# A change to a kernel

A Trainium2 kernel in Tile for eight cores. Each change is traced through the code before it is run; then its result is given, and at the end why.

## The inputs

From the reference program:

~~~python
D_MODEL = 1024
BATCH = 1
SEQ = 512
DEPTH = 2
DIFF_HEADS = 4
DIFF_HEAD_DIM = 64
DIFF_WIDTH = DIFF_HEADS * 2 * DIFF_HEAD_DIM
SB_HEADS = 8
SB_HEAD_DIM = 64
SB_WIDTH = SB_HEADS * SB_HEAD_DIM
IN_COLS = 3 * DIFF_WIDTH + 3 * SB_WIDTH + 2 * D_MODEL
FFN_HIDDEN = -(-(8 * D_MODEL) // (3 * 256)) * 256
Q_BLOCK = 128
ROPE_THETA = 10000.0
NORM_EPS = 1e-6
kernel_name = "hybrid_diffattn_stickbreaking_gated"
_drawn_inputs = setup_float32
def setup_float32(seed: int = 0) -> dict:
    key = jax.random.key(0)
    ks = jax.random.split(key, 14)
    f32 = jnp.float32
    nrm = lambda k, shape, scale: jax.random.normal(k, shape, f32) * scale
    return {
        "x": nrm(ks[0], (BATCH, SEQ, D_MODEL), 1.0),
        "norm_attn": 1.0 + nrm(ks[1], (DEPTH, D_MODEL), 0.02),
        "w_in": nrm(ks[2], (DEPTH, D_MODEL, IN_COLS), D_MODEL ** -0.5),
        "b_gate": nrm(ks[3], (DEPTH, 2 * D_MODEL), 0.02),
        "diff_lambda": nrm(ks[4], (DEPTH, 4, DIFF_HEAD_DIM), 0.1),
        "diff_subln": 1.0 + nrm(ks[5], (DEPTH, 2 * DIFF_HEAD_DIM), 0.02),
        "w_o_diff": nrm(ks[6], (DEPTH, DIFF_WIDTH, D_MODEL), DIFF_WIDTH ** -0.5),
        "w_o_sb": nrm(ks[7], (DEPTH, SB_WIDTH, D_MODEL), SB_WIDTH ** -0.5),
        "w_out": nrm(ks[8], (DEPTH, D_MODEL, D_MODEL), D_MODEL ** -0.5),
        "norm_ffn": 1.0 + nrm(ks[9], (DEPTH, D_MODEL), 0.02),
        "w_ffn_in": nrm(ks[10], (DEPTH, D_MODEL, 2 * FFN_HIDDEN), D_MODEL ** -0.5),
        "w_ffn_out": nrm(ks[11], (DEPTH, FFN_HIDDEN, D_MODEL), FFN_HIDDEN ** -0.5),
        "norm_final": 1.0 + nrm(ks[12], (D_MODEL,), 0.02),
    }
def setup_float32(seed=0):
    import zlib
    import numpy as np
    out = dict(_drawn_inputs(seed))
    spreads = {}
    factors = {'b_gate': 8.0, 'diff_subln': 4.787, 'norm_ffn': 2.958, 'norm_final': 2.889}
    for name, (base, spread) in spreads.items():
        noise = np.random.default_rng([zlib.crc32(name.encode()), seed]).standard_normal(out[name].shape)
        drawn = base * np.exp(spread * noise) if base else spread * noise
        out[name] = __import__('jax').numpy.asarray(drawn.astype(out[name].dtype))
    for name, factor in factors.items():
        out[name] = (out[name] * factor).astype(out[name].dtype)
    return out
def setup_inputs():
    return {k: jnp.asarray(v).astype(jnp.bfloat16) for k, v in setup_float32(0).items()}
~~~

## The kernel

This version passes the check below. Parts that the changes do not touch are left out, as marked.

~~~python
import math
import ml_dtypes
import numpy as np
import concourse.bass as bass
from concourse import mybir
BF = mybir.dt.bfloat16
F32 = mybir.dt.float32
F16 = mybir.dt.float16
ALU = mybir.AluOpType
ACT = mybir.ActivationFunctionType
AX = mybir.AxisListType
P = 128
S = 512
D = 1024
T = 64
HID = 352
EPS = 1e-6
NEG = -1.0e30
KT = ((0, 128), (128, 128), (256, 96))
LE, SP, SL = "natural_log_exp_and_others", "softplus", "silu_and_others"
def input_shard_spec():
    ax = ("core_a", "core_b", "hbm")
    return {"x": (None, ax, None), "w_ffn_out": (None, ax, None), "b_gate": (None, ax)}
def _constants():
    r = np.arange(P)
    ident = np.eye(P)
    mq = np.where(r[None, :] > r[:, None], NEG, 0.0)
    mks = np.where(r[:, None] >= r[None, :], NEG, 0.0)
    nu = np.where(r[:, None] >= r[None, :], -1.0, 0.0)
    rot = np.zeros((P, P))
    for b in (0, 64):
        for m in range(32):
            rot[b + m + 32, b + m] = -1.0
            rot[b + m, b + m + 32] = 1.0
    return np.concatenate([ident, mq, mks, nu, rot], 1).astype(ml_dtypes.bfloat16)
def _rope():
    inv = 10000.0 ** (-np.arange(0, 64, 2, dtype=np.float64) / 64.0)
    ang = np.arange(S)[None, :] * inv[np.arange(64) % 32][:, None]
    return np.stack([np.cos(ang), np.sin(ang)], 1).astype(np.float16)
def _parity():
    t = np.zeros((8, P, 2), np.float32)
    for c in range(8):
        t[c, :, c % 2] = 1.0
    return t
def kernel(tc, ins, outs):
# ... lines 46 to 53 left out
    NOSYNC = mybir.DependencyInfo(mybir.DependencyClass.NoSync, mybir.DependencyReason.DATA)
    SYNC = mybir.DependencyInfo(mybir.DependencyClass.Sync, mybir.DependencyReason.DATA)
# ... lines 56 to 62 left out
    ):
        def bank(name, dtype=F32):
            return psp.tile([P, 512 if dtype == F32 else 1024], dtype, name=name, tag="bank")
        def table(name):
            nc.scalar.preload_act_table_set(name)
        lut = nc.scalar.activation
        pe = nc.tensor.matmul
        def pm(out_, lhsT, rhs, start=False):
            pe(out_, lhsT, rhs, start=start, stop=True, skip_group_check=True)
        order = tc.manual_schedule(engines={mybir.EngineType.PE, mybir.EngineType.Activation, mybir.EngineType.DVE, mybir.EngineType.Pool})
        def flat(ap):
            return ap.rearrange("p a b -> p (a b)")
        x_tok = cst.tile([T, D], BF, name="x_tok")
        nc.sync.dma_start(out=x_tok[:], in_=ins["x"][0])
        ident_t = cst.tile([P, P], BF, name="ident_t")
        nc.scalar.dma_start(out=ident_t[:], in_=c_id[:])
        cc_t = cst.tile([P, 4, P], BF, name="cc_t")
        nc.scalar.dma_start(out=cc_t[:].rearrange("p a b -> p (a b)"), in_=c_const[:])
        rows_a = cst.tile([16, P], BF, name="rows_a")
        nc.scalar.dma_start(out=rows_a[:], in_=ins["norm_attn"].rearrange("l (k p) -> (l k) p", p=P))
        table(LE)
        IDENT = ident_t[:]
        MQ, MKS, NU, ROT = (cc_t[:, i, :] for i in range(4))
        fill_t = cst.tile([P, 4, P], BF, name="fill_t")
        ONES, MEAN, NONES, MDV = (fill_t[:, i, :] for i in range(4))
        warm = cst.tile([P, S], BF, name="warm")
# ... lines 89 to 91 left out
        epsc = cst.tile([P, 1], F32, name="epsc")
        onec = cst.tile([P, 1], F32, name="onec")
        onef = cst.tile([1, P], F32, name="onef")
        kzs = act.tile([P, S], BF, name="kzs")
        kzd = act.tile([P, S], BF, name="kzd")
# ... lines 97 to 101 left out
        vd = act.tile([P, 4, 129], BF, name="vd")
        nc.vector.memset(vd[:, :, 128:129], 1.0)
        def warm_up(n):
            ps = bank("warm_ps")
            for _ in range(n):
                pm(ps[:], warm[:, 0:P], warm[:], True)
        chain = []
        def bulk(dst, src, after=None, depth=4):
            d = nc.sync.dma_start(out=dst, in_=src)
            if after is not None:
                tc.add_manual_dep(d.ins, after.ins.name, SYNC, reason="load order")
            if len(chain) >= depth:
                tc.add_manual_dep(d.ins, chain[-depth].ins.name, SYNC, reason="load order")
            chain.append(d)
            return d
        def win_views(l):
            src = ins["w_in"][l].rearrange("(k p) c -> p k c", p=P)
            return src, src.rearrange("p k (b c) -> p k b c", b=10)
        def load_win_qk(l, after=None, depth=4):
            w = wts.tile([P, 8, 448], BF, name="win")
            src, v10 = win_views(l)
            for d, b in ((128, 3), (192, 4), (0, 0), (64, 1)):
                bulk(w[:, :, d:d + 64], v10[:, :, b, bass.ds(pid * 64, 64)], after, depth)
            return w
        def load_win_v(l, w, after=None):
            src, v10 = win_views(l)
            for h in range(2):
                bulk(w[:, 4 * h:4 * h + 4, 256:384], v10[:, 4 * h:4 * h + 4, 2, bass.ds((pid // 2) * 128, 128)], after)
            bulk(w[:, :, 384:448], v10[:, :, 5, bass.ds(pid * 64, 64)])
        def load_win_g(l):
            src, v10 = win_views(l)
            g = wts.tile([P, 8, 256], BF, name="wing")
            for h in range(2):
                bulk(g[:, 4 * h:4 * h + 4, :], src[:, 4 * h:4 * h + 4, bass.ds(3072 + pid * 256, 256)])
            return g
        def small(dst, src):
            d = nc.sync.dma_start(out=dst, in_=src)
            tc.add_manual_dep(d.ins, chain[-1].ins.name, NOSYNC, reason="load order")
        def load_mat(nm, l, tag, n, after=None, depth=4):
            t = wo_t[tag]
            v = ins[nm][l].rearrange("(k p) c -> p k c", p=P)
            for h in sorted(range(n), key=lambda h: h % 2 if n == 8 else h):
                bulk(t[:, h, :], v[:, h, :], after, depth)
            return t
        def load_ffn(l, h0=0, h1=4, after=None):
            if h0 == 0:
                W[l]["ffi"] = wts.tile([P, 8, 2, HID], BF, name="wfi")
            a = W[l]["ffi"]
            v = ins["w_ffn_in"][l].rearrange("(k p) (b c) -> p k b c", p=P, b=2)
            for h in range(h0, h1):
                for b in range(2):
                    bulk(a[:, 2 * h:2 * h + 2, b, :], v[:, 2 * h:2 * h + 2, b, bass.ds(pid * HID, HID)], after)
        def load_wfo(l, after=None):
            b = wts.tile([P, 3, D], BF, name="wfo")
            w = ins["w_ffn_out"][l]
            for t, (c0, cn) in enumerate(KT):
                bulk(b[0:cn, t, :], w[c0:c0 + cn, :], after)
            return b
        W = [dict(), dict()]
        W[0]["in"] = load_win_qk(0, None, 8)
        hr_all = rcv.tile([P, 2, 4, 2, 8, T], BF, name="hr")
        hrt = [hr_all[:, i] for i in range(2)]
        hr = [[t[:, q] for q in range(4)] for t in hrt] * 2
        wo_all = wts.tile([P, 8, D], BF, name="woa")
        wo_t = {"wos": wo_all[:, 0:4], "wod": wo_all[:, 4:8], "wout": wts.tile([P, 8, D], BF, name="wout")}
        rr = [rcv.tile([P, 8, T], F32, name=f"rr{i}") for i in range(4)]
        rs = [[rcv.tile([P, 8, 2, T], BF, name=f"rs_{q}") for q in range(4)]] * 2
        gr = [[rcv.tile([P, 8, T], BF, name=f"gr{l}_{g}") for g in range(2)] for l in range(2)]
        osr = [rcv.tile([P, 8, T], BF, name=f"osr{l}") for l in range(2)]
        odr = [rcv.tile([P, 8, T], BF, name=f"odr{l}") for l in range(2)]
        yr = rcv.tile([P, 8, D], BF, name="yr")
        shared = [t[:] for g in rs[0:1] + gr for t in g] + [t[:] for t in rr + osr + odr + [hr_all, yr, wo_all, wo_t["wout"]]]
        with tc.collective(replica_groups=[list(range(8))], shared_outs=shared, sems=48) as cc, order:
            sem_i = [0]
            def exchange(dst, src, **kw):
                s = cc.sems[sem_i[0]]
                sem_i[0] += 1
                inc = cc.remote_dma_broadcast_einops(dst, src, remote_sem=s, **kw)
                cc.wait_inc(s, inc, acquire=[dst])
            def to_tokens(dst, src):
                exchange(dst, src[:].rearrange("p (s f) -> p s f", s=8), rearrange="R p S f -> S p R f")
            class Gather:
                def __init__(self, i, gcol):
                    self.i, self.g = i, gcol
                    self.h = tmp.tile([P, 8, T], BF, name="h", bufs=2)
                    self.sq = tmp.tile([P, 8, T], BF, name="sq")
                def send_one(self, j):
                    exchange(hr[self.i][j // 2][:, j % 2:j % 2 + 1], self.h[:, j:j + 1, :], repeat="R p c f -> S p c R f")
                def send(self, q):
                    exchange(hr[self.i][q], self.h[:, 2 * q:2 * q + 2, :], repeat="R p c f -> S p c R f")
                def square(self, x, j0, n):
                    lut(self.sq[:, j0:j0 + n, :], x[:, j0:j0 + n, :], ACT.Square)
                def stats(self, j0, n):
                    if j0 == 0:
                        self.ps = bank("nrm")
                    for j in range(j0, j0 + n):
                        pm(self.ps[:, 0:T], MEAN, self.sq[:, j, :], j == 0)
                def finish(self):
                    t_ = tmp.tile([P, T], F32, name="lnr")
                    r = tmp.tile([P, T], F32, name="rstd")
                    lut(t_[:], self.ps[:, 0:T], ACT.Ln, bias=epsc[:])
                    i_ = lut(r[:], t_[:], ACT.Exp, scale=-0.5)
                    exchange(rr[self.i][:], r[:], repeat="R p f -> S p R f")
                    return i_
            def gain(x, gcol, nm):
                g = tmp.tile([P, 8, T], F32, name=nm)
                nc.gpsimd.tensor_tensor(g[:], x[:], gcol.unsqueeze(2).broadcast_to([P, 8, T]), ALU.mult)
                return g
            cols = cst.tile([P, 46], F32, name="cols")
            pc = bank("pcol", BF)
            xt = act.tile([P, 8, T], F32, name="xt0")
# ... lines 213 to 218 left out
            G = Gather(0, cols[:, 0:8])
            for q in range(4):
                last_h = nc.vector.tensor_tensor(G.h[:, 2 * q:2 * q + 2, :], xp[:, 2 * q * T:(2 * q + 2) * T].rearrange("p (a b) -> p a b", a=2), cols[:, 2 * q:2 * q + 2].unsqueeze(2).broadcast_to([P, 2, T]), ALU.mult)
                G.send(q)
            lut(flat(G.sq[:]), xp[:, 0:512], ACT.Square)
            warm_up(4)
            G.stats(0, 8)
            nc.vector.tensor_copy(flat(xt[:]), xp[:, 0:512])
            got = G.finish()
            rope = cst.tile([P, 2, S], F16, name="rope")
            rows_b = cst.tile([26, P], BF, name="rows_b")
            lamr = cst.tile([1, 2, 4, 64], BF, name="lamr")
            par = cst.tile([P, 2], F32, name="par")
            rows2 = cst.tile([4, P], BF, name="rows2")
# ... lines 233 to 240 left out
            class Proj:
                def __init__(self, l):
                    self.l = l
                    self.sb, self.df = bank("ps_sb"), bank("ps_df")
                def piece(self, q):
                    w = W[self.l]["in"]
                    ks = (2 * q, 2 * q + 1)
                    sides = ((self.sb, 128), (self.df, 0))
                    for k, (ps, c) in [(k, s_) for s_ in sides for k in ks] if q == 3 else [(k, s_) for k in ks for s_ in sides]:
                        pe(ps[:], w[:, k, c:c + 128], hr[2 * self.l][q][:, k % 2], start=k == 0, stop=k == 7)
            subln = cst.tile([P, 2], F32, name="subln")
            nbias = cst.tile([P, 4], F32, name="nbias")
            lamc = cst.tile([P, 2], F32, name="lamc")
            sums = cst.tile([1, 4], F32, name="sums")
            esum = cst.tile([1, 4], F32, name="esum")
            nlam = cst.tile([1, 2], F32, name="nlam")
            lam_init = [0.8 - 0.6 * math.exp(-0.3 * l) for l in range(2)]
            prod = cst.tile([1, 2, 2, 64], F32, name="prod")
            def parameters(step, spare=None):
                if step == 0:
                    pm(spare[:, 384:410], rows_b[:], IDENT[0:26, 0:26])
                    pm(spare[:, 410:414], rows2[:], IDENT[0:4, 0:4])
                    nc.vector.tensor_copy(cols[:, 16:46], spare[:, 384:414])
                    nc.gpsimd.tensor_scalar(nbias[:], cols[:, 42:46], -1.0, None, ALU.mult)
                    for l in range(2):
                        nc.gpsimd.tensor_scalar(subln[:, l:l + 1], cols[:, 40 + l:41 + l], 1.0 - lam_init[l], None, ALU.mult)
                    nc.gpsimd.tensor_tensor(prod[:], lamr[:, :, 0::2, :], lamr[:, :, 1::2, :], ALU.mult)
                elif step == 1:
                    nc.vector.tensor_reduce(sums[:], prod[:].rearrange("o l a d -> o (l a) d"), AX.X, ALU.add)
                elif step == 2:
                    lut(esum[:], sums[:], ACT.Exp)
                    for l in range(2):
                        nc.vector.scalar_tensor_tensor(nlam[:, l:l + 1], esum[:, 2 * l + 1:2 * l + 2], -lam_init[l], esum[:, 2 * l:2 * l + 1], ALU.add, ALU.subtract)
                else:
                    lp = bank("lamp")
                    pe(lp[:, 0:2], onef[:], nlam[:], start=True, stop=True)
                    nc.vector.tensor_copy(lamc[:], lp[:, 0:2])
            table(SP)
            for dst, src in (
                (rows_b[0:16, :], ins["norm_ffn"].rearrange("l (k p) -> (l k) p", p=P)),
                (rows_b[16:24, :], ins["norm_final"].rearrange("(k p) -> k p", p=P)),
                (rows_b[24:26, :], ins["diff_subln"][:, :]),
                (rows2[:], ins["b_gate"].rearrange("l (b p) -> (l b) p", p=P)),
                (lamr[:], ins["diff_lambda"][:, :, :].unsqueeze(0)),
            ):
                nc.scalar.dma_start(out=dst, in_=src)
# ... lines 287 to 289 left out
            for l in range(2):
                w = W[l]["in"]
                hq = hr[2 * l]
                ra = flat(rr[2 * l][:])
                vs = tmp.tile([P, 4, 2, 64], BF, name="vs")
                rtok = tmp.tile([P, 4], F32, name="rtok")
                rpar = tmp.tile([P, 4, 2], F32, name="rpar")
                vb = {}
                def v_mm(t, k0=0, k1=8):
                    h, u = t // 2, t % 2
                    if u == 0 and k0 == 0:
                        vb[h] = bank(f"v{h}")
                    for k in range(k0, k1):
                        pm(vb[h][:, u * 192:u * 192 + 192], flat(hq[k // 2][:, k % 2, 2 * t:2 * t + 2, :]), w[:, k, 256:448], u == 0 and k == 0)
                def v_sb(h):
                    v3 = vb[h][:, 0:384].rearrange("p (t c) -> p t c", t=2)
                    t = slice(2 * h, 2 * h + 2)
                    nc.vector.tensor_tensor(vs[:, t], v3[:, :, 128:192].unsqueeze(2).broadcast_to([P, 2, 2, 64]), rpar[:, t].unsqueeze(3).broadcast_to([P, 2, 2, 64]), ALU.mult)
                def v_df(h):
                    v3 = vb[h][:, 0:384].rearrange("p (t c) -> p t c", t=2)
                    t = slice(2 * h, 2 * h + 2)
                    nc.vector.tensor_tensor(vd[:, t, 0:128], v3[:, :, 0:128], rtok[:, t].unsqueeze(2).broadcast_to([P, 2, P]), ALU.mult)
                qs = tmp.tile([P, S], BF, name="qs")
                nc.vector.tensor_tensor(qs[:], pj.sb[:], ra, ALU.mult)
                nc.vector.tensor_scalar(kzs[0:64, :], qs[64:128, :], 0.125, None, ALU.mult)
                qk = tmp.tile([P, S], BF, name="qk")
# ... lines 316 to 319 left out
                rdiag = tmp.tile([P, 4, P], F32, name="rdiag")
                nc.gpsimd.tensor_tensor(rdiag[:], ra.rearrange("p (a b) -> p a b", a=4), IDENT.unsqueeze(1).broadcast_to([P, 4, P]), ALU.mult)
                if l == 0:
                    nc.gpsimd.tensor_copy(rope[64:128], rope[0:64])
                zb = [bank("z0"), bank("z1"), bank("z2")]
                z = [zb[0][:, 0:512], zb[1][:, 0:384], zb[2][:, 0:256], zb[2][:, 256:384]]
                sp = []
                def z_mm(j):
                    n = S - P * j
                    pm(z[j], kzs[:, P * j:P * j + P], qs[:, P * j:S], j < 3)
                    pm(z[j][:, 0:P], IDENT, MKS)
                def z_sp(j):
                    s_ = tmp.tile([P, S - P * j], BF, name=f"sp{j}")
                    lut(s_[:], z[j], ACT.Softplus)
                    sp.append(s_)
                z_mm(0)
# ... lines 336 to 343 left out
                z_sp(3)
                table(LE)
                t1 = tmp.tile([P, S], BF, name="t1")
                nc.vector.tensor_tensor(t1[:], qk[:], rope[:, 0, :], ALU.mult)
                t2 = tmp.tile([P, S], BF, name="t2")
                nc.vector.tensor_tensor(t2[:], ps_rot[:], rope[:, 1, :], ALU.mult)
                dq = tmp.tile([P, S], BF, name="dq")
                nc.vector.tensor_tensor(dq[:], t1[:], t2[:], ALU.add)
                nc.vector.tensor_scalar(kzd[0:64, :], dq[64:128, :], 0.125, None, ALU.mult)
                if l == 0:
                    v_mm(0)
                else:
                    v_mm(1, 5, 8)
                nc.vector.tensor_reduce(rtok[:], rdiag[:], AX.X, ALU.add)
                nc.gpsimd.tensor_tensor(rpar[:], rtok[:].unsqueeze(2).broadcast_to([P, 4, 2]), par[:].unsqueeze(1).broadcast_to([P, 4, 2]), ALU.mult)
                sb_ = [bank("s3"), bank("s2"), bank("s1")]
                s = [sb_[2][:, 256:384], sb_[2][:, 0:256], sb_[1][:, 0:384], sb_[0][:, 0:512]]
                mx = tmp.tile([P, 4], F32, name="mx")
                def s_mm(i):
                    n = P * (i + 1)
                    pm(s[i], dq[:, P * i:P * i + P], kzd[:, 0:n], i > 0)
                    pm(s[i][:, P * i:n], IDENT, MQ)
                def u_mm(j):
                    n = S - P * j
                    pm(z[j], NU, sp[j][:])
                    for i in range(j + 1, 4):
                        pm(z[j][:, P * (i - j):n], NONES, sp[i][:])
                at = []
                def u_exp(j):
                    a_ = tmp.tile([P, S - P * j], BF, name=f"at{j}")
                    lut(a_[:], z[j], ACT.Exp)
                    at.append(a_)
                p_ = [None] * 4
                pt = [None] * 4
                ptb = {}
                def p_max(i):
                    nc.vector.reduce_max(mx[:, i:i + 1], s[i], AX.X, negate=True)
                def p_exp(i):
                    p_[i] = tmp.tile([P, P * (i + 1)], BF, name=f"p{i}")
                    lut(p_[i][:], s[i], ACT.Exp, bias=mx[:, i:i + 1])
                def p_turn(i):
                    if i % 2:
                        ptb[i // 2] = bank("ptb", BF)
                    c = 512 * (1 - i % 2)
                    for j in range(i + 1):
                        nc.tensor.transpose(ptb[i // 2][:, c + P * j:c + P * j + P], p_[i][:, P * j:P * j + P], IDENT)
                    pt[i] = tmp.tile([P, P * (i + 1)], BF, name=f"sp{3 - i}")
                def p_copy(i, eng):
                    c = 512 * (1 - i % 2)
                    eng(pt[i][:], ptb[i // 2][:, c:c + P * (i + 1)])
# ... lines 394 to 434 left out
                gp = [tmp.tile([P, S], F32, name=f"gp{g}") for g in range(2)]
                gt = [tmp.tile([P, S], BF, name=f"gt{g}") for g in range(2)]
                def gate_mm(g, u, k0=0, k1=8):
                    if k0 == 0:
                        gps[g, u] = bank(f"g{g}{u}")
                    for k in range(k0, k1):
                        pe(gps[g, u][:, 0:256], wg[:, k, 128 * g:128 * g + 128], hq[k // 2][:, k % 2, 4 * u:4 * u + 4, :].rearrange("p a b -> p (a b)"), start=k == 0, stop=k == 7)
                def gate_ev(g, u):
                    c = slice(256 * u, 256 * u + 256)
                    nc.vector.tensor_tensor(gp[g][:, c], gps[g, u][:, 0:256], ra[:, c], ALU.mult)
                cs = [slice(0, 256), slice(256, 512), slice(0, 512)]
                def gate_exp(g, u):
                    lut(gp[g][:, cs[u]], gp[g][:, cs[u]], ACT.Exp, bias=nbias[:, 2 * l + g:2 * l + g + 1], scale=-1.0)
                def gate_ln(g, u):
                    lut(gp[g][:, cs[u]], gp[g][:, cs[u]], ACT.Ln, bias=onec[:])
                def gate_out(g):
                    return lut(gt[g][:], gp[g][:], ACT.Exp, scale=-1.0)
                rl = tmp.tile([P, 4], F32, name="rl")
                ot = tmp.tile([P, 4, P], BF, name="ot")
                def o_norm(h, act_engine):
                    nc.vector.reciprocal(rl[:, 2 * h:2 * h + 2], pob[h][:, 128:258:129])
                    for u in range(2):
                        i = 2 * h + u
                        if act_engine:
                            nc.scalar.mul(ot[:, i, :], pob[h][:, u * 129:u * 129 + 128], rl[:, i:i + 1])
                        else:
                            nc.vector.tensor_scalar(ot[:, i, :], pob[h][:, u * 129:u * 129 + 128], rl[:, i:i + 1], None, ALU.mult)
                pob = [bank("po_d0"), bank("po_d1")]
                def po_mm(i):
                    for j in range(i + 1):
                        pm(pob[i // 2][:, (i % 2) * 129:(i % 2) * 129 + 129], pt[i][:, P * j:P * j + P], vd[:, j, :], i % 2 == 1 and j == 0)
                gate_mm(0, 0, 0, 2)
                po_mm(3)
# ... lines 468 to 475 left out
                for j in range(4):
                    pm(po[:, P * j:S], flat(vs[:, j]), at[j][:], j == 0)
                od = tmp.tile([P, S], BF, name="od")
                gate_mm(0, 0, 2, 5)
                pot = [bank("pot0", BF), bank("pot1", BF)]
                for i in (2, 3, 0, 1):
                    nc.tensor.transpose(pot[i // 2][:, (i % 2) * P:(i % 2 + 1) * P], ot[:, i, :], IDENT)
                nc.scalar.copy(od[:, 256:512], pot[1][:, 0:256])
                nc.vector.tensor_copy(od[:, 0:256], pot[0][:, 0:256])
# ... lines 485 to 487 left out
                osb = tmp.tile([P, S], BF, name="osb")
# ... lines 489 to 503 left out
                dd = tmp.tile([P, 4 * T], BF, name="dd")
                dsq = tmp.tile([P, 4 * T], BF, name="dsq")
                psq = bank("psq")
                lnd = tmp.tile([P, 4 * T], F32, name="lnd")
                dr = tmp.tile([P, 4 * T], F32, name="dr")
                dn = tmp.tile([P, 4 * T], BF, name="dn")
# ... lines 510 to 512 left out
                def half_mm(ps, wt, mv, g):
                    for jj in range(4):
                        j = 2 * jj + g
                        for k in range(4):
                            pm(ps[g][:, jj * T:(jj + 1) * T], wt[:, k, j * P:(j + 1) * P], mv[:, k, :], jj == 0 and k == 0)
                nc.vector.scalar_tensor_tensor(dd[:].rearrange("p (a b) -> p a b", a=4), odr[l][:, 1::2, :], lamc[:, l:l + 1], odr[l][:, 0::2, :], ALU.mult, ALU.add)
                nc.vector.tensor_tensor(dsq[:], dd[:], dd[:], ALU.mult)
                pe(psq[:, 0:4 * T], MDV, dsq[:], start=True, stop=True)
                gate_mm(1, 1, 4, 8)
                gate_ev(1, 0)
                lut(lnd[:], psq[:, 0:4 * T], ACT.Ln, bias=epsc[:])
                lut(dr[:], lnd[:], ACT.Exp, scale=-0.5)
                gate_out(0)
                to_tokens(gr[l][0][:], gt[0])
                ob = tmp.tile([P, 4, T], BF, name="ob")
                nc.vector.tensor_tensor(ob[:], osr[l][:, 0::2, :], osr[l][:, 1::2, :], ALU.add)
                gate_ev(1, 1)
                nc.vector.scalar_tensor_tensor(dn[:], dd[:], subln[:, l:l + 1], dr[:], ALU.mult, ALU.mult)
# ... lines 531 to 538 left out
                m1 = [tmp.tile([P, 4, T], BF, name=f"m1{g}") for g in range(2)]
                m2 = [tmp.tile([P, 4, T], BF, name=f"m2{g}") for g in range(2)]
                ms = [tmp.tile([P, 4, T], BF, name=f"ms{g}") for g in range(2)]
                def gated(dst, ps, g, c):
                    nc.vector.tensor_tensor(dst[g][:], ps[g][:, 0:4 * T].rearrange("p (a b) -> p a b", a=4), gr[l][g][:, c:c + 4, :], ALU.mult)
# ... lines 544 to 547 left out
                gated(m2, psd, 0, 0)
                nc.vector.tensor_tensor(ms[0][:], m1[0][:], m2[0][:], ALU.add)
                odd = tmp.tile([P, S], BF, name="t1")
                for ps_, c in ((pso, 0), (psd, 1)):
                    nc.vector.tensor_copy(odd[:, 256 * c:256 * c + 256], ps_[1][:, 0:4 * T])
                for m_, c in ((m1, 0), (m2, 1)):
                    nc.vector.tensor_tensor(m_[1][:], odd[:, 256 * c:256 * c + 256].rearrange("p (a b) -> p a b", a=4), gr[l][1][:, 4 - 4 * c:8 - 4 * c, :], ALU.mult)
                nc.vector.tensor_tensor(ms[1][:], m1[1][:], m2[1][:], ALU.add)
                psx = [bank(f"psx{q}") for q in range(4)]
                psx_0 = bank("psx_0")
                xps = [psx_0[:, 0:T]] + [psx[j // 2][:, (j % 2) * T:(j % 2 + 1) * T] for j in range(1, 8)]
                x1 = act.tile([P, 8, T], F32, name=f"x1_{l}")
                G = Gather(2 * l + 1, cols[:, 16 + 8 * l:24 + 8 * l])
                def x_mm(js, mt, g):
                    for kk in range(4):
                        for j in js:
                            pm(xps[j], wout[:, 2 * kk + g, j * P:(j + 1) * P], mt[g][:, kk, :], (j % 2 == 0 or j == 1) and kk == 0 and g == 0 and mt is not m2)
                for q in range(4):
                    for mt in (m1, m2) if q == 0 else (ms,):
                        x_mm((2 * q, 2 * q + 1), mt, 0)
                for q in range(4):
                    if q == 0:
                        for j in (0, 1):
                            x_mm((j,), m1, 1)
                            x_mm((j,), m2, 1)
                    else:
                        x_mm((2 * q, 2 * q + 1), ms, 1)
                    for j in (2 * q, 2 * q + 1):
                        last_h = nc.vector.scalar_tensor_tensor(G.h[:, j, :], xps[j], cols[:, 16 + 8 * l + j:17 + 8 * l + j], xtg[:, j, :], ALU.mult, ALU.add)
                        if q == 0:
                            G.send_one(j)
                    if q:
                        G.send(q)
                for q in range(4):
                    if q == 0:
                        for j in (0, 1):
                            nc.vector.tensor_tensor(x1[:, j, :], xps[j], xt[:, j, :], ALU.add)
                    else:
                        nc.vector.tensor_tensor(flat(x1[:, 2 * q:2 * q + 2, :]), psx[q][:, 0:2 * T], flat(xt[:, 2 * q:2 * q + 2, :]), ALU.add)
                    if q % 2:
                        G.square(x1, 2 * q - 2, 4)
                gcol = cols[:, 8:16] if l == 0 else cols[:, 32:40]
                wfi = W[l]["ffi"]
                fq = hr[2 * l + 1]
                raf = flat(rr[2 * l + 1][:])
                am = tmp.tile([P, 3, S], BF, name="am")
                pg = [bank(f"fg{t}") for t in range(2)]
                pu = [bank(f"fu{t}") for t in range(2)]
                pw = [bank(f"fw{h}") for h in range(2)]
                def f_mm(t, k):
                    c0, cn = KT[t]
                    mv = fq[k // 2][:, k % 2]
                    a_ = pe(pg[t][0:cn, :], wfi[:, k, 0, c0:c0 + cn], mv, start=k == 0, stop=k == 7)
                    pe(pu[t][0:cn, :], wfi[:, k, 1, c0:c0 + cn], mv, start=k == 0, stop=k == 7)
                    return a_
                def f_act(t):
                    c0, cn = KT[t]
                    gg = tmp.tile([P, S], F32, name="gg", bufs=2)
                    nc.vector.tensor_tensor(gg[0:cn, :], pg[t][0:cn, :], raf[0:cn, :], ALU.mult)
                    sg = tmp.tile([P, S], BF, name="sg", bufs=2)
                    lut(sg[0:cn, :], gg[0:cn, :], ACT.Silu)
                    uu = tmp.tile([P, S], BF, name="uu", bufs=2)
                    nc.vector.tensor_tensor(uu[0:cn, :], pu[t][0:cn, :], raf[0:cn, :], ALU.mult)
                    nc.vector.tensor_tensor(am[0:cn, t, :], sg[0:cn, :], uu[0:cn, :], ALU.mult)
                ft = tmp.tile([P, 4], F32, name="ftok")
                def w_mm(tt):
                    o_ = pw[tt // 2][:, (tt % 2) * 192:(tt % 2) * 192 + 192].rearrange("p (b c) -> p b c", b=2)
                    for k in range(8):
                        pm(o_, flat(fq[k // 2][:, k % 2, 2 * tt:2 * tt + 2, :]), wfi[:, k, :, 256:HID], tt % 2 == 0 and k == 0)
                def w_act():
                    sg = tmp.tile([P, S], BF, name="sg", bufs=2)
                    aw = tmp.tile([P, S], BF, name="uu", bufs=2)
                    for tt in range(4):
                        c = (tt % 2) * 192
                        o_ = slice(96 * tt, 96 * tt + 96)
                        lut(sg[:, o_], pw[tt // 2][:, c:c + 96], ACT.Silu, scale=ft[:, tt:tt + 1])
                    for tt in range(4):
                        c = (tt % 2) * 192
                        o_ = slice(96 * tt, 96 * tt + 96)
                        nc.vector.scalar_tensor_tensor(aw[:, o_], pw[tt // 2][:, c + 96:c + 192], ft[:, tt:tt + 1], sg[:, o_], ALU.mult, ALU.mult)
                    return aw
                def w_tr(aw):
                    pt_ = bank("fwt", BF)
                    for tt in range(4):
                        nc.tensor.transpose(pt_[0:96, tt * P:(tt + 1) * P], aw[:, 96 * tt:96 * tt + 96], IDENT)
                    nc.vector.tensor_copy(am[0:96, 2, :], pt_[0:96, 0:S])
                f_mm(0, 0)
                f_mm(0, 1)
                f_mm(0, 2)
                G.stats(0, 8)
                got = G.finish()
                if l == 0:
                    x1g = gain(x1, gcol, "x1g")
                    W[1]["in"] = load_win_qk(1, last_h)
                    wfo = load_wfo(0)
                    load_win_v(1, W[1]["in"])
                    W[1]["g"] = load_win_g(1)
                    W[1]["os"] = load_mat("w_o_sb", 1, "wos", 4)
                else:
                    wfo = load_wfo(1, last_h)
                table(SL)
                for k in range(3, 8):
                    f_mm(0, k)
                rdiag = tmp.tile([P, 4, P], F32, name="rdiag")
                nc.gpsimd.tensor_tensor(rdiag[:], raf.rearrange("p (a b) -> p a b", a=4), IDENT.unsqueeze(1).broadcast_to([P, 4, P]), ALU.mult)
                f_act(0)
                nc.vector.tensor_reduce(ft[:], rdiag[:], AX.X, ALU.add)
                for tt in range(4):
                    w_mm(tt)
                aw = w_act()
                for k in range(6):
                    f_mm(1, k)
                w_tr(aw)
                for k in (6, 7):
                    f_mm(1, k)
                f_act(1)
                table(LE)
                if l == 1:
                    break
                x2 = act.tile([P, 8, T], F32, name=f"x2_{l}")
                G = Gather(2, gcol)
                yg = G.h
                def fo_mm(j, ps, ts):
                    for t in ts:
                        c0, cn = KT[t]
                        pe(ps[:], wfo[0:cn, t, j * P:(j + 1) * P], am[0:cn, t, :], start=t == 0, stop=t == 1)
                def rs_mm(q, c0=0, cn=2):
                    ps = bank(f"rs{q}{c0}")
                    for r in range(8):
                        pe(ps[:, 0:cn * T], IDENT, flat(rs[l][q][:, r, c0:c0 + cn]), start=r == 0, stop=r == 7)
                    return ps
                def rs_out(q, ps, c0=0, cn=2):
                    for c in range(cn):
                        j = 2 * q + c0 + c
                        nc.vector.scalar_tensor_tensor(yg[:, j, :], ps[:, c * T:(c + 1) * T], gcol[:, j:j + 1], x1g[:, j, :], ALU.mult, ALU.add)
                    if cn == 2:
                        G.send(q)
                    else:
                        G.send_one(j)
                    js = slice(2 * q + c0, 2 * q + c0 + cn)
                    nc.vector.tensor_tensor(flat(x2[:, js, :]), ps[:, 0:cn * T], flat(x1[:, js, :]), ALU.add)
                    G.square(x2, 2 * q + c0, cn)
                pf = [None] * 8
                for j in range(4):
                    pf[j] = bank(f"fo{j}")
                    fo_mm(j, pf[j], (0, 2))
                def fo_pair(q):
                    fo = tmp.tile([P, 2, S], BF, name="fo", bufs=3)
                    for jj in range(2):
                        j = 2 * q + jj
                        if pf[j] is None:
                            pf[j] = bank(f"fo{j}")
                            fo_mm(j, pf[j], (0, 2, 1))
                        else:
                            fo_mm(j, pf[j], (1,))
                        if jj == 0:
                            nc.scalar.copy(fo[:, jj, :], pf[j][:])
                        else:
                            nc.vector.tensor_copy(fo[:, jj, :], pf[j][:])
                        if q == 3:
                            exchange(rs[l][q][:, :, jj:jj + 1], fo[:, jj:jj + 1].rearrange("p c (s f) -> p c s f", s=8), rearrange="R p c S f -> S p R c f")
                    if q < 3:
                        exchange(rs[l][q][:], fo[:].rearrange("p c (s f) -> p c s f", s=8), rearrange="R p c S f -> S p R c f")
# ... lines 711 to 721 left out
                pj.piece(0)
                r3 = rs_mm(3, 0, 1)
                rs_out(3, r3, 0, 1)
                r3 = rs_mm(3, 1, 1)
                rs_out(3, r3, 1, 1)
                G.stats(0, 6)
                pj.piece(1)
                G.stats(6, 2)
                got = G.finish()
                W[1]["od"] = load_mat("w_o_diff", 1, "wod", 4, got)
                W[1]["out"] = load_mat("w_out", 1, "wout", 8)
                load_ffn(1)
                table(SP)
                pj.piece(2)
                pj.piece(3)
                xt = x2
            U = T // 4
            am_u = am[:].rearrange("p t (r u f) -> p t u r f", r=8, u=4)
            out_u = out[0].rearrange("(r u f) d -> u f r d", r=8, u=4)
            ydst = [W[1]["out"][0:U], yr[0:U], wo_all[0:U], hr_all[0:U].rearrange("p a b c d e -> p (a b c d e)").rearrange("p (r f) -> p r f", r=8)]
            fb = {}
            cuts = [[(0, 4), (4, 4)]] * 3 + [[(0, 4), (4, 2), (6, 2)]]
            def fu_mm(u, ts, part=slice(0, 3)):
                for i, (j0, jn) in list(enumerate(cuts[u]))[part]:
                    if (u, i) not in fb:
                        fb[u, i] = bank(f"fz{u}{i}")
                    for jj in range(jn):
                        j = j0 + jj
                        for t in ts:
                            c0, cn = KT[t]
                            pm(fb[u, i][:, jj * P:(jj + 1) * P].rearrange("p (r f) -> p r f", r=8), wfo[0:cn, t, j * P:(j + 1) * P], am_u[0:cn, t, u], jj == 0 and t == 0)
            def fu_send(u):
                fo = tmp.tile([P, 8, 8, U], BF, name="fo", bufs=3)
                for i, (j0, jn) in enumerate(cuts[u]):
                    dst = fo[:, :, j0:j0 + jn, :].rearrange("p s j f -> p j s f")
                    src = fb[u, i][:, 0:jn * P].rearrange("p (j s f) -> p j s f", j=jn, s=8)
                    if i == 1:
                        nc.vector.tensor_copy(dst, src)
                    else:
                        nc.scalar.copy(dst, src)
                exchange(rs[1][u][:].rearrange("p r c f -> p r (c f)"), fo[:].rearrange("p s j f -> p s (j f)"), rearrange="R p S f -> S p R f")
            ysq, yg = {}, {}
            def y_sum(u):
                ps = bank(f"ru{u}")
                for r in range(8):
                    pe(ps[:, 0:P], IDENT, flat(rs[1][u][:, r]), start=r == 0, stop=r == 7)
                x2 = tmp.tile([P, 8, U], F32, name="x2u", bufs=4)
                nc.vector.tensor_tensor(x2[:], ps[:, 0:P].rearrange("p (j f) -> p j f", j=8), x1[:, :, u * U:(u + 1) * U], ALU.add)
                yg[u] = tmp.tile([P, 8, U], BF, name="ygu", bufs=4)
                nc.vector.tensor_tensor(yg[u][:], x2[:], gcol.unsqueeze(2).broadcast_to([P, 8, U]), ALU.mult)
                ysq[u] = tmp.tile([P, 8, U], BF, name="ysu", bufs=4)
                lut(ysq[u][:], x2[:], ACT.Square)
            yt, psr, rt = {}, {}, {}
            def y_sq(u):
                psr[u] = bank("psr")
                for j in range(8):
                    pm(psr[u][0:U, 0:1], ysq[u][:, j, :], MEAN[:, 0:1], j == 0)
            def y_tr(u):
                yt[u] = [bank("yta", BF), bank("ytb", BF)]
                for h, j0, j1 in ((0, 0, 3), (1, 3, 8)):
                    for j in range(j0, j1):
                        nc.tensor.transpose(yt[u][h][0:U, (j - j0) * P:(j - j0 + 1) * P], yg[u][:, j, :], IDENT)
            def y_stat(u):
                rl = tmp.tile([U, 1], F32, name="rlu", bufs=4)
                rt[u] = tmp.tile([U, 1], F32, name="rtu", bufs=4)
                lut(rl[:], psr[u][0:U, 0:1], ACT.Ln, bias=epsc[0:U, :])
                lut(rt[u][:], rl[:], ACT.Exp, scale=-0.5)
            def y_fin(u):
                ytok = tmp.tile([U, D], BF, name="ytok", bufs=4)
                done = nc.scalar.mul(ytok[:, 0:384], yt[u][0][0:U, 0:384], rt[u][:])
                nc.vector.tensor_scalar(ytok[:, 384:D], yt[u][1][0:U, 0:640], rt[u][:], None, ALU.mult)
                if u == 3:
                    for half, eng in ((slice(384, D), nc.sync), (slice(0, 384), nc.scalar)):
                        exchange(ydst[u][:, :, half], ytok[:, half], repeat="R p f -> S p R f")
                        if half.start:
                            for v in (1, 2):
                                d = nc.sync.dma_start(out=out_u[v], in_=ydst[v])
                                tc.add_manual_dep(d.ins, done.ins.name, SYNC, reason="store order")
                        eng.dma_start(out=out_u[u][:, :, half], in_=ydst[u][:, :, half])
                else:
                    exchange(ydst[u], ytok[:], repeat="R p f -> S p R f")
                    if u == 0:
                        nc.sync.dma_start(out=out_u[u], in_=ydst[u])
            fu_mm(0, (0, 2))
            fu_mm(1, (0, 2))
            fu_mm(0, (1,))
            fu_send(0)
            fu_mm(1, (1,))
            fu_send(1)
            fu_mm(2, (0, 2, 1))
            fu_send(2)
            y_sum(0)
            fu_mm(3, (0, 2, 1), slice(0, 1))
            y_sum(1)
            fu_mm(3, (0, 2, 1), slice(1, 3))
            fu_send(3)
            y_sq(0)
            y_tr(0)
            y_stat(0)
            y_fin(0)
            y_sq(1)
            y_stat(1)
            y_tr(1)
            y_fin(1)
            y_sum(2)
            y_sum(3)
            y_sq(2)
            y_stat(2)
            y_tr(2)
            y_fin(2)
            y_sq(3)
            y_stat(3)
            y_tr(3)
            y_fin(3)
~~~

## The check

Each version is built for the chip and then run in the instruction-level simulator with its race detector on. The run must end, and the outputs must be finite and agree with the reference within bounds. A version can fail by a data race, a semaphore race, a deadlock, NaN or inf, wrong values, a read of memory that it has not written, or a refusal by the build. The simulator fills memory that was never written with NaN and refuses most reads of bytes that still belong to an earlier tile. Tile gives a tile its slot at its first write; tiles of one tag take their slots in the order in which the code first writes them, while other ready work may be reordered; a deadlock over slots is found when the kernel is built. The race detector takes semaphore waits and drains, with what follows from them, as order. Queue order serves between TensorE's matmuls and transposes, except in the row-tile case below; on another engine it does not order a compute instruction's write after an earlier compute instruction's read, whatever the distance. It also counts as data races, when nothing orders them, two engines on one PSUM bank and 32-partition quadrant, reads included; two matmuls from different row tiles of one tiling mode into one bank and quadrant; and two Pool instructions in which different Q7 cores both read or both write the same 16 partitions, the cores being counted from each operand's start partition. A wait on an engine's compute instruction covers its earlier compute instructions. Most reads of SBUF or PSUM bytes last written under another tensor's name are refused, padding included.

## Change 1, to the kernel above

~~~diff
--- before.py
+++ after.py
@@ -591,6 +591,8 @@
                 fq = hr[2 * l + 1]
                 raf = flat(rr[2 * l + 1][:])
                 am = tmp.tile([P, 3, S], BF, name="am")
+                if l == 1:
+                    break
                 pg = [bank(f"fg{t}") for t in range(2)]
                 pu = [bank(f"fu{t}") for t in range(2)]
                 pw = [bank(f"fw{h}") for h in range(2)]
@@ -643,8 +645,6 @@
                     load_win_v(1, W[1]["in"])
                     W[1]["g"] = load_win_g(1)
                     W[1]["os"] = load_mat("w_o_sb", 1, "wos", 4)
-                else:
-                    wfo = load_wfo(1, last_h)
                 table(SL)
                 for k in range(3, 8):
                     f_mm(0, k)
@@ -662,8 +662,6 @@
                     f_mm(1, k)
                 f_act(1)
                 table(LE)
-                if l == 1:
-                    break
                 x2 = act.tile([P, 8, T], F32, name=f"x2_{l}")
                 G = Gather(2, gcol)
                 yg = G.h
@@ -735,8 +733,51 @@
                 pj.piece(2)
                 pj.piece(3)
                 xt = x2
+            H = T // 2
+            rr3 = rr[3][:]
+            ft = tmp.tile([P, 4], F32, name="ftok")
+            rdiag = tmp.tile([P, 4, P], F32, name="rdiag")
+            hb, wb = {}, {}
+            def h_mm(h, t, k):
+                if k == 0:
+                    hb[h, t] = bank(f"h{h}{t}")
+                c0 = KT[t][0]
+                for b in range(2):
+                    pm(hb[h, t][:, 256 * b:256 * b + 256].rearrange("p (r f) -> p r f", r=8), wfi[:, k, b, c0:c0 + P], fq[k // 2][:, k % 2, :, H * h:H * h + H], k == 0 and b == 0)
+            def h_act(h, t):
+                r3 = rr3[:, :, H * h:H * h + H]
+                gg = tmp.tile([P, S], F32, name="gg", bufs=2)
+                v8 = lambda x: x.rearrange("p (r f) -> p r f", r=8)
+                nc.vector.tensor_tensor(v8(gg[:, 0:256]), v8(hb[h, t][:, 0:256]), r3, ALU.mult)
+                sg = tmp.tile([P, S], BF, name="sg", bufs=2)
+                lut(sg[:, 0:256], gg[:, 0:256], ACT.Silu)
+                uu = tmp.tile([P, S], BF, name="uu", bufs=2)
+                nc.vector.tensor_tensor(v8(uu[:, 0:256]), v8(hb[h, t][:, 256:512]), r3, ALU.mult)
+                nc.vector.tensor_tensor(am[:, t, 256 * h:256 * h + 256], sg[:, 0:256], uu[:, 0:256], ALU.mult)
+            def hw_diag(h):
+                nc.gpsimd.tensor_tensor(rdiag[:, 2 * h:2 * h + 2].rearrange("p b (r f) -> p b r f", r=4), rr3[:, :, H * h:H * h + H].rearrange("p (b r) f -> p b r f", b=2), IDENT.rearrange("p (r f) -> p r f", r=4).unsqueeze(1).broadcast_to([P, 2, 4, H]), ALU.mult)
+            def hw_mm(h):
+                wb[h] = bank(f"hw{h}")
+                for b in range(2):
+                    o_ = wb[h][:, 192 * b:192 * b + 192].rearrange("p (b c) -> p b c", b=2)
+                    for k in range(8):
+                        pm(o_, fq[k // 2][:, k % 2, 4 * b:4 * b + 4, H * h:H * h + H], wfi[:, k, :, 256:HID], b == 0 and k == 0)
+            def hw_act(h):
+                sg = tmp.tile([P, S], BF, name="sg", bufs=2)
+                aw = tmp.tile([P, S], BF, name="uu", bufs=2)
+                nc.vector.tensor_reduce(ft[:, 2 * h:2 * h + 2], rdiag[:, 2 * h:2 * h + 2], AX.X, ALU.add)
+                for b in range(2):
+                    lut(sg[:, 96 * b:96 * b + 96], wb[h][:, 192 * b:192 * b + 96], ACT.Silu, scale=ft[:, 2 * h + b:2 * h + b + 1])
+                for b in range(2):
+                    nc.vector.scalar_tensor_tensor(aw[:, 96 * b:96 * b + 96], wb[h][:, 192 * b + 96:192 * b + 192], ft[:, 2 * h + b:2 * h + b + 1], sg[:, 96 * b:96 * b + 96], ALU.mult, ALU.mult)
+                return aw
+            def hw_tr(h, aw):
+                pt_ = bank("fwt", BF)
+                for b in range(2):
+                    nc.tensor.transpose(pt_[0:96, b * P:(b + 1) * P], aw[:, 96 * b:96 * b + 96], IDENT)
+                nc.vector.tensor_copy(am[0:96, 2, 256 * h:256 * h + 256], pt_[0:96, 0:256])
             U = T // 4
-            am_u = am[:].rearrange("p t (r u f) -> p t u r f", r=8, u=4)
+            am_u = am[:].rearrange("p t (h r u f) -> p t h u r f", h=2, r=8, u=2)
             out_u = out[0].rearrange("(r u f) d -> u f r d", r=8, u=4)
             ydst = [W[1]["out"][0:U], yr[0:U], wo_all[0:U], hr_all[0:U].rearrange("p a b c d e -> p (a b c d e)").rearrange("p (r f) -> p r f", r=8)]
             fb = {}
@@ -749,7 +790,7 @@
                         j = j0 + jj
                         for t in ts:
                             c0, cn = KT[t]
-                            pm(fb[u, i][:, jj * P:(jj + 1) * P].rearrange("p (r f) -> p r f", r=8), wfo[0:cn, t, j * P:(j + 1) * P], am_u[0:cn, t, u], jj == 0 and t == 0)
+                            pm(fb[u, i][:, jj * P:(jj + 1) * P].rearrange("p (r f) -> p r f", r=8), wfo[0:cn, t, j * P:(j + 1) * P], am_u[0:cn, t, u // 2, u % 2], jj == 0 and t == 0)
             def fu_send(u):
                 fo = tmp.tile([P, 8, 8, U], BF, name="fo", bufs=3)
                 for i, (j0, jn) in enumerate(cuts[u]):
@@ -788,47 +829,69 @@
                 lut(rt[u][:], rl[:], ACT.Exp, scale=-0.5)
             def y_fin(u):
                 ytok = tmp.tile([U, D], BF, name="ytok", bufs=4)
-                done = nc.scalar.mul(ytok[:, 0:384], yt[u][0][0:U, 0:384], rt[u][:])
+                nc.scalar.mul(ytok[:, 0:384], yt[u][0][0:U, 0:384], rt[u][:])
                 nc.vector.tensor_scalar(ytok[:, 384:D], yt[u][1][0:U, 0:640], rt[u][:], None, ALU.mult)
                 if u == 3:
                     for half, eng in ((slice(384, D), nc.sync), (slice(0, 384), nc.scalar)):
                         exchange(ydst[u][:, :, half], ytok[:, half], repeat="R p f -> S p R f")
-                        if half.start:
-                            for v in (1, 2):
-                                d = nc.sync.dma_start(out=out_u[v], in_=ydst[v])
-                                tc.add_manual_dep(d.ins, done.ins.name, SYNC, reason="store order")
                         eng.dma_start(out=out_u[u][:, :, half], in_=ydst[u][:, :, half])
                 else:
                     exchange(ydst[u], ytok[:], repeat="R p f -> S p R f")
-                    if u == 0:
-                        nc.sync.dma_start(out=out_u[u], in_=ydst[u])
-            fu_mm(0, (0, 2))
-            fu_mm(1, (0, 2))
-            fu_mm(0, (1,))
+                    nc.sync.dma_start(out=out_u[u], in_=ydst[u])
+            for k in range(3):
+                h_mm(0, 0, k)
+                h_mm(0, 1, k)
+            G.stats(0, 8)
+            G.finish()
+            wfo = load_wfo(1, last_h)
+            table(SL)
+            for k in range(3, 8):
+                h_mm(0, 0, k)
+                h_mm(0, 1, k)
+            hw_diag(0)
+            hw_diag(1)
+            h_act(0, 0)
+            h_act(0, 1)
+            hw_mm(0)
+            aw0 = hw_act(0)
+            hw_mm(1)
+            aw1 = hw_act(1)
+            for k in range(4):
+                h_mm(1, 0, k)
+            hw_tr(0, aw0)
+            for k in range(4, 8):
+                h_mm(1, 0, k)
+            hw_tr(1, aw1)
+            h_act(1, 0)
+            fu_mm(0, (0, 2, 1))
             fu_send(0)
-            fu_mm(1, (1,))
+            for k in range(8):
+                h_mm(1, 1, k)
+            h_act(1, 1)
+            table(LE)
+            fu_mm(1, (0, 2, 1))
             fu_send(1)
             fu_mm(2, (0, 2, 1))
             fu_send(2)
             y_sum(0)
             fu_mm(3, (0, 2, 1), slice(0, 1))
-            y_sum(1)
+            y_sq(0)
+            y_stat(0)
             fu_mm(3, (0, 2, 1), slice(1, 3))
             fu_send(3)
-            y_sq(0)
             y_tr(0)
-            y_stat(0)
             y_fin(0)
+            y_sum(1)
             y_sq(1)
             y_stat(1)
             y_tr(1)
             y_fin(1)
             y_sum(2)
-            y_sum(3)
             y_sq(2)
             y_stat(2)
             y_tr(2)
             y_fin(2)
+            y_sum(3)
             y_sq(3)
             y_stat(3)
             y_tr(3)
~~~

### Trace

1. Hunks in order.
 - An early `break` for l == 1 after the `am` tile; `f_mm`, `w_mm` and the rest are skipped on that trip.
 - `wfo = load_wfo(1, last_h)` leaves the loop.
 - The old late `break` goes.
 - New helpers `h_mm`, `h_act`, `hw_diag`, `hw_mm`, `hw_act`, `hw_tr` use tags `ftok`, `rdiag`, `gg`, `sg`, `uu` and `bank`; `am_u` gets a half index `h`.
 - `fu_mm` takes `am_u[0:cn, t, u // 2, u % 2]`.
 - `y_fin` stores each `u` at once; the `done` dependency goes.
 - The closing sequence is reordered.

2. Names after the early `break`. `gcol`, `wfi`, `fq = hr[3]`, `am`, `x1`, `last_h` and `G` (`Gather(2 * l + 1)`, index 3) are all bound before it. `hr` is `[hr0, hr1] * 2`, so `hr[3]` is the second half of `hr_all`, which G sends to. `rr3 = rr[3][:]` is what `G.finish()` fills. `wfo` is rebound after `G.finish()` and before the first `fu_mm`. Nothing is read unbound.

3. `h_mm` shapes and flags. The moving operand is `[128, 8, 32]`, 256 columns, into `256 * b` of a 512-column bank. At k=0, b=0 `start` clears the bank's bits; b=1, k=0 lacks it, finds its columns clear and overwrites. For k=1..7 both add. One open group per bank holds, since h00 and h01 have separate banks. This is the Trainium skill's PSUM idiom of `first_mm` only on the first matmul with disjoint columns.

4. Is the token order right? `h_act` writes column 256h + 32r + f of `am`, f in 0..31. `am_u` splits this as h, r=8, u=2, f=16. For u=0: h=0, f 0..15; u=2: h=1, so token 32 + f inside each core's 64; u=3: 48 + f. `out_u` uses r*64 + u*16 + f. These agree, and `x1[:, :, u * U:(u + 1) * U]` does too.

5. The 96-row remainder. `hw_mm` with b=1 takes r = 4..7, so partition 32(r-4)+f. `hw_diag` multiplies rr at (b, r, f) by the identity column 32r'+f, and the reduction over 128 columns leaves the value of partition p's token in `ft[:, 2h + b]`. `hw_tr` puts b at columns 128b, then 256h, giving 256h + 128b + 32r' + f = 256h + 32r + f. It matches step 4. Flags: b=0, k=0 starts, b=1 uses columns 192..383, clear by then.

6. Is the new stationary operand legal? `fq[k // 2][:, k % 2, 4 * b:4 * b + 4, H * h:H * h + H]` is `[128, 4, 32]` with row step 64, not a flat run as `w_mm` had. It gives 128 columns for 128 output partitions, stays inside the partition, and starts on element alignment. The skill restricts an operand's partitions to dim 0 and lets later dims be element steps, which this keeps. Whether the builder's shape check takes a two-dimensional free part there is not printed; it stays a risk.

7. The other operands. `hw_diag` has three free dims at most, as `v_sb` has on DVE, and all operands are in SBUF, so Pool is allowed. The two calls write disjoint halves of `rdiag`, each core on its own partitions. DVE reads at most one PSUM tensor in `h_act` and `hw_act` (`wb` with `sg`, and a scalar from SBUF). ACT and DVE both read `wb[h]`; Tile serializes a same-bank pair within a tensor.

8. PSUM slots. The total of `bank` slots is left out. In code order the live tiles up to `fu_send(3)` are: h00, h01, nrm (3); then h00, h01 drain, hw0, hw1 (at most 4); h10 with fwt; fz00, fz01; h11; fz10, fz11; fz20, fz21, ru0; fz30, psr; fz31, fz32. Every reader that frees a tile precedes the need in code order, and PE, ACT, DVE and Pool are in manual order, so no slot cycle arises. The old code held fg, fu and fw tiles, more at once.

9. SBUF rotation. `uu` with two slots: two in `h_act(0, *)`, then aw0, aw1. `h_act(1, 0)` takes the next one and needs aw0 released; `hw_tr(0, aw0)` stands before it. `h_act(1, 1)` needs aw1, read by `hw_tr(1, aw1)`, also before. `sg` and `gg` drain in order. Tile shapes under these tags are unchanged, so no space grows.

10. First reads of `am`. `fu_mm(0)` and `fu_mm(1)` read half 0: t=0,1 from `h_act(0, *)`, rows 0:96 of t=2 from `hw_tr(0)`. `fu_mm(2)` and `(3)` read half 1, after `h_act(1, 0)`, `h_act(1, 1)` and `hw_tr(1)`. No unwritten bytes.

11. Tables. `G.finish()` runs Ln and Exp under the old set, then `table(SL)`; all Silus end with `h_act(1, 1)`, then `table(LE)`. `fu_send(0)` copies in between; the skill says copy is filler in every set. `y_sum` and `y_stat` come after LE.

12. Can a remote write hit bytes still read? `ydst[3]` covers partitions 0..15 of all of `hr_all`, including `fq`, and `h_mm(1, 1, k)` now reads `fq` after `fu_send(0)`. Another core sends y for u=3 only after `y_sum(3)`, hence after this core's `fu_send(3)`, whose copies wait for fz3 matmuls issued on PE after `h_mm(1, 1, 7)`. Matmuls complete in order, so that read is closed. `ydst[0]` (wout) needs `fu_send(0)`, behind the last `x_mm`; `ydst[2]` (wo_all) needs `fu_send(2)`. `rs[1]` aliases `rs[0]`, read in layer 0 before these sends can happen.

13. Removed order. The `done` edge only delayed stores of u=1,2; each store still follows `cc.wait_inc(s, inc, acquire=[dst])` on its `ydst`. Could a store block a send another core awaits? Arrival u needs every core's send u, which stands earlier in the same program everywhere, so no ring forms. The exchange count is unchanged: four `rs`, three whole y sends and two halves.

14. Reordered y steps. `y_sq(u)` follows `y_sum(u)`, `y_stat(u)` follows `y_sq(u)`, and `y_fin(u)` follows `y_tr(u)` and `y_stat(u)` for each u. The `bufs=4` tags hold all four.

15. Weighing: no fault followed through. The riskiest new access is the late `fq` read against the remote write into `hr_all`, closed by `fu_send(3)` coming after `h_mm(1, 1, k)`; behind it is the strided stationary operand of `hw_mm`, where only an unseen shape check could refuse. The forecast is that this version will pass.

Verdict before the run: it passes the check (chance of passing: 79 in 100).

### Result

The version was refused by the build.

~~~text
AssertionError: matmul: the stationary operand (lhsT) lowers to [[8192, 128], [64, 4], [1, 32]], which must be a [K, M] pattern with exactly one free dimension (got 3 dims including the partition dim); slice or rearrange lhsT so its free dims merge (the compiler back end: "RHS AP can only have one free dimension")
~~~

## Trying a fix

The message refuses a stationary operand whose free part is `[64, 4], [1, 32]`; `[8192, 128]` is the partition dim, 8192 elements being one row of `hr_all`. Change 1 made it in `hw_mm`: `fq[...][:, k % 2, 4 * b:4 * b + 4, H * h:H * h + H]` takes 32 of every 64 tokens from four cores, so the dims cannot merge. The old `w_mm` took full 64-token rows and flattened them. Step 6 met the risk and left it open. A repair needs one free dim while keeping the halves. Swapping operands gives it: `wfi[:, k, b, 256:352]` is one run of 96, and the strided tokens move, as in `h_mm`. The result lands already transposed, so the `hw_*` helpers go. The other printed stationary operands of the change have one free dim.

~~~diff
--- before.py
+++ after.py
@@ -736,45 +736,22 @@
             H = T // 2
             rr3 = rr[3][:]
-            ft = tmp.tile([P, 4], F32, name="ftok")
-            rdiag = tmp.tile([P, 4, P], F32, name="rdiag")
-            hb, wb = {}, {}
+            hb = {}
             def h_mm(h, t, k):
                 if k == 0:
                     hb[h, t] = bank(f"h{h}{t}")
-                c0 = KT[t][0]
+                c0, cn = KT[t]
                 for b in range(2):
-                    pm(hb[h, t][:, 256 * b:256 * b + 256].rearrange("p (r f) -> p r f", r=8), wfi[:, k, b, c0:c0 + P], fq[k // 2][:, k % 2, :, H * h:H * h + H], k == 0 and b == 0)
+                    pm(hb[h, t][0:cn, 256 * b:256 * b + 256].rearrange("p (r f) -> p r f", r=8), wfi[:, k, b, c0:c0 + cn], fq[k // 2][:, k % 2, :, H * h:H * h + H], k == 0 and b == 0)
             def h_act(h, t):
-                r3 = rr3[:, :, H * h:H * h + H]
+                cn = KT[t][1]
+                r3 = rr3[0:cn, :, H * h:H * h + H]
                 gg = tmp.tile([P, S], F32, name="gg", bufs=2)
                 v8 = lambda x: x.rearrange("p (r f) -> p r f", r=8)
-                nc.vector.tensor_tensor(v8(gg[:, 0:256]), v8(hb[h, t][:, 0:256]), r3, ALU.mult)
+                nc.vector.tensor_tensor(v8(gg[0:cn, 0:256]), v8(hb[h, t][0:cn, 0:256]), r3, ALU.mult)
                 sg = tmp.tile([P, S], BF, name="sg", bufs=2)
-                lut(sg[:, 0:256], gg[:, 0:256], ACT.Silu)
+                lut(sg[0:cn, 0:256], gg[0:cn, 0:256], ACT.Silu)
                 uu = tmp.tile([P, S], BF, name="uu", bufs=2)
-                nc.vector.tensor_tensor(v8(uu[:, 0:256]), v8(hb[h, t][:, 256:512]), r3, ALU.mult)
-                nc.vector.tensor_tensor(am[:, t, 256 * h:256 * h + 256], sg[:, 0:256], uu[:, 0:256], ALU.mult)
-            def hw_diag(h):
-                nc.gpsimd.tensor_tensor(rdiag[:, 2 * h:2 * h + 2].rearrange("p b (r f) -> p b r f", r=4), rr3[:, :, H * h:H * h + H].rearrange("p (b r) f -> p b r f", b=2), IDENT.rearrange("p (r f) -> p r f", r=4).unsqueeze(1).broadcast_to([P, 2, 4, H]), ALU.mult)
-            def hw_mm(h):
-                wb[h] = bank(f"hw{h}")
-                for b in range(2):
-                    o_ = wb[h][:, 192 * b:192 * b + 192].rearrange("p (b c) -> p b c", b=2)
-                    for k in range(8):
-                        pm(o_, fq[k // 2][:, k % 2, 4 * b:4 * b + 4, H * h:H * h + H], wfi[:, k, :, 256:HID], b == 0 and k == 0)
-            def hw_act(h):
-                sg = tmp.tile([P, S], BF, name="sg", bufs=2)
-                aw = tmp.tile([P, S], BF, name="uu", bufs=2)
-                nc.vector.tensor_reduce(ft[:, 2 * h:2 * h + 2], rdiag[:, 2 * h:2 * h + 2], AX.X, ALU.add)
-                for b in range(2):
-                    lut(sg[:, 96 * b:96 * b + 96], wb[h][:, 192 * b:192 * b + 96], ACT.Silu, scale=ft[:, 2 * h + b:2 * h + b + 1])
-                for b in range(2):
-                    nc.vector.scalar_tensor_tensor(aw[:, 96 * b:96 * b + 96], wb[h][:, 192 * b + 96:192 * b + 192], ft[:, 2 * h + b:2 * h + b + 1], sg[:, 96 * b:96 * b + 96], ALU.mult, ALU.mult)
-                return aw
-            def hw_tr(h, aw):
-                pt_ = bank("fwt", BF)
-                for b in range(2):
-                    nc.tensor.transpose(pt_[0:96, b * P:(b + 1) * P], aw[:, 96 * b:96 * b + 96], IDENT)
-                nc.vector.tensor_copy(am[0:96, 2, 256 * h:256 * h + 256], pt_[0:96, 0:256])
+                nc.vector.tensor_tensor(v8(uu[0:cn, 0:256]), v8(hb[h, t][0:cn, 256:512]), r3, ALU.mult)
+                nc.vector.tensor_tensor(am[0:cn, t, 256 * h:256 * h + 256], sg[0:cn, 0:256], uu[0:cn, 0:256], ALU.mult)
             U = T // 4
             am_u = am[:].rearrange("p t (h r u f) -> p t h u r f", h=2, r=8, u=2)
@@ -849,18 +826,14 @@
                 h_mm(0, 0, k)
                 h_mm(0, 1, k)
-            hw_diag(0)
-            hw_diag(1)
             h_act(0, 0)
             h_act(0, 1)
-            hw_mm(0)
-            aw0 = hw_act(0)
-            hw_mm(1)
-            aw1 = hw_act(1)
-            for k in range(4):
+            for k in range(8):
+                h_mm(0, 2, k)
+            h_act(0, 2)
+            for k in range(8):
+                h_mm(1, 2, k)
+            h_act(1, 2)
+            for k in range(8):
                 h_mm(1, 0, k)
-            hw_tr(0, aw0)
-            for k in range(4, 8):
-                h_mm(1, 0, k)
-            hw_tr(1, aw1)
             h_act(1, 0)
             fu_mm(0, (0, 2, 1))
~~~

Every stationary operand of `h_mm` is now one run of 128 or 96 weights, so the refusal goes. The 96-row result needs 512 columns, exactly one bank, and writes `am[0:96, 2]` at the columns `fu_mm` reads. No tag grows, and all reads of `fq` still precede `fu_send(3)`. The build stopped early, so a second fault in the reordered stores, the remote writes or the left-out slot counts may still show; that is the main risk. Chance of passing: 77 in 100.

The patched version passed the check.

The run confirms that the build takes the 96-column weight slices as stationary operand and that values and order hold. The patched version was not run on a chip. The patch cures the fault and keeps both token halves. It gives up the token-stationary remainder and its two `hw_tr` transposes, streaming 16 · 256 columns per half where `hw_mm` streamed 16 · 192. No run tested the moved `h_mm(1, 2, k)` alone.

## Why change 1 failed

The rule that decides is the build's own: in a matmul without a DoubleRow `perf_mode`, as here, the stationary operand must be a [K, M] pattern with exactly one free dimension, after mergeable dims are merged. A moving operand is not held to it, which is why `h_mm` may stream the half-token slice of `fq`.

Before the change the lines were protected by `flat(fq[k // 2][:, k % 2, 2 * tt:2 * tt + 2, :])`, a contiguous run of 128 elements.

On a chip. The build refuses this version, so no program exists and nothing reaches a chip.

The trace in hindsight. Step 6 found the right line and the right shape, "`[128, 4, 32]` with row step 64, not a flat run as `w_mm` had", and then let it through. It opened the step as a question of legality but answered with the rule about partitions coming from dim 0, which governs which partitions an operand touches, not how many free dims a stationary operand may have. It left the shape check as an unseen risk, and step 15 ranked the line second behind the `hr_all` write. Apart from the refusal, step 3's sentence that one open group per bank holds is false: the groups b=0 and b=1 of `h_mm` are open together in one bank. They are safe by the reason that step 3 also gives, a single `start` in the bank and disjoint columns.

The printed code gave a strong sign: `w_mm` and `v_mm` both wrap their stationary slice of `fq` or `hq` in `flat(...)`, while in `fu_mm` the moving operand `am_u[0:cn, t, u]` stays multi-dimensional. Calling `flat` on the new slice could not have made one run of it, because taking 32 of 64 tokens leaves a gap. The other operand, `wfi[:, k, :, 256:HID]`, is two runs of 96, one for each b, and the patched version makes each run a stationary operand of its own.

To carry over. When a change slices the lhsT of a matmul without a DoubleRow `perf_mode` more finely, write out its [step, count] pairs and check that the free dims merge into one; in such a matmul a pattern whose free dims do not merge can be accepted as the moving operand, but is refused as the stationary one.
